# Expert activations: the two-part column sums now cover steps 4 to 47 of the first half, with the additions moved from the Vector engine to GpSimd

A Trainium2 kernel in raw Bass, reviewed for correctness before it was run.

## The reference

~~~python
import jax, jax.numpy as jnp
from jax import lax
import numpy as np
D_MODEL = 1024
BATCH = 1
SEQ = 256
DEPTH = 4
CHUNK = 64
Q_BLOCK = 128
N_MIXERS = 3
N_FOX = (DEPTH + 2) // 3
N_GLA = (DEPTH + 1) // 3
N_HGRN = DEPTH // 3
EPS = 1e-6
FOX_HEADS = 16
FOX_HEAD_DIM = D_MODEL // FOX_HEADS
FOX_IN = 4 * D_MODEL + FOX_HEADS
GLA_HEADS = 4
GLA_DK = D_MODEL // 2 // GLA_HEADS
GLA_DV = D_MODEL // GLA_HEADS
GLA_RANK = 16
GLA_TAU = 16.0
GLA_IN = 2 * GLA_HEADS * GLA_DK + 2 * D_MODEL + GLA_RANK
HGRN_EXPAND = 128
HGRN_HEADS = D_MODEL // HGRN_EXPAND
HGRN_DV = D_MODEL // HGRN_HEADS
HGRN_IN = 4 * D_MODEL
PEER_HEADS = 8
PEER_NKEYS = 128
PEER_EXPERTS = PEER_NKEYS * PEER_NKEYS
PEER_DQ = 256
PEER_TOPK = 16
PEER_TOKEN_BLOCK = 128
kernel_name = "hybrid_fox_gla_hgrn2_peer_trunk"
def rms_norm(x, g):
    xf = x.astype(jnp.float32)
    y = xf * lax.rsqrt(jnp.mean(xf * xf, axis=-1, keepdims=True) + EPS)
    return (y * g.astype(jnp.float32)).astype(x.dtype)
def to_heads(a, n_heads):
    B, T, W = a.shape
    return a.reshape(B, T, n_heads, W // n_heads).transpose(0, 2, 1, 3)
def from_heads(a):
    B, H, T, d = a.shape
    return a.transpose(0, 2, 1, 3).reshape(B, T, H * d)
def forgetting_attention(q, k, v, log_f):
    B, H, T, d = q.shape
    c = jnp.cumsum(log_f, axis=-1)
    scale = d ** -0.5
    outs = []
    for i in range(T // Q_BLOCK):
        lo, hi = i * Q_BLOCK, (i + 1) * Q_BLOCK
        s = jnp.einsum('bhqd,bhkd->bhqk', q[:, :, lo:hi], k[:, :, :hi]).astype(jnp.float32) * scale
        s = s + (c[:, :, lo:hi, None] - c[:, :, None, :hi])
        mask = (lo + jnp.arange(Q_BLOCK))[:, None] >= jnp.arange(hi)[None, :]
        p = jax.nn.softmax(jnp.where(mask, s, -jnp.inf), axis=-1)
        outs.append(jnp.einsum('bhqk,bhkd->bhqd', p.astype(v.dtype), v[:, :, :hi]))
    return jnp.concatenate(outs, axis=2)
def chunked_gated_linear_attention(q, k, v, log_g):
    B, H, T, dk = q.shape
    dv = v.shape[-1]
    n = T // CHUNK
    def to_chunks(a):
        return a.astype(jnp.float32).reshape(B, H, n, CHUNK, a.shape[-1]).transpose(2, 0, 1, 3, 4)
    causal = jnp.tril(jnp.ones((CHUNK, CHUNK), dtype=bool))[:, :, None]
    def step(S, inp):
        qc, kc, vc, gc = inp
        b = jnp.cumsum(gc, axis=2)
        diff = b[:, :, :, None, :] - b[:, :, None, :, :]
        decay = jnp.where(causal, jnp.exp(jnp.where(causal, diff, 0.0)), 0.0)
        scores = jnp.einsum('bhtd,bhsd,bhtsd->bhts', qc, kc, decay)
        o = jnp.einsum('bhts,bhsv->bhtv', scores, vc) + jnp.einsum('bhtd,bhdv->bhtv', qc * jnp.exp(b), S)
        b_end = b[:, :, -1:, :]
        S = S * jnp.exp(b_end[:, :, 0, :, None]) + jnp.einsum('bhsd,bhsv->bhdv', kc * jnp.exp(b_end - b), vc)
        return S, o
    S0 = jnp.zeros((B, H, dk, dv), jnp.float32)
    _, o = lax.scan(step, S0, (to_chunks(q), to_chunks(k), to_chunks(v), to_chunks(log_g)))
    return o.transpose(1, 2, 0, 3, 4).reshape(B, H, T, dv).astype(v.dtype)
def fox_mixer(x, w_in, b_f, q_gain, k_gain, w_out):
    proj = x @ w_in
    q, k, v, g, f = jnp.split(proj, [D_MODEL, 2 * D_MODEL, 3 * D_MODEL, 4 * D_MODEL], axis=-1)
    q = rms_norm(to_heads(q, FOX_HEADS), q_gain)
    k = rms_norm(to_heads(k, FOX_HEADS), k_gain)
    log_f = jax.nn.log_sigmoid((f + b_f).astype(jnp.float32)).transpose(0, 2, 1)
    o = forgetting_attention(q, k, to_heads(v, FOX_HEADS), log_f)
    o = o * jax.nn.sigmoid(to_heads(g, FOX_HEADS))
    return from_heads(o) @ w_out
def gla_mixer(x, w_in, w_up, b_alpha, out_gain, w_out):
    gk = GLA_HEADS * GLA_DK
    proj = x @ w_in
    q, k, v, r, low = jnp.split(proj, [gk, 2 * gk, 2 * gk + D_MODEL, 2 * gk + 2 * D_MODEL], axis=-1)
    log_a = jax.nn.log_sigmoid((low @ w_up + b_alpha).astype(jnp.float32)) / GLA_TAU
    o = chunked_gated_linear_attention(to_heads(q, GLA_HEADS) * (GLA_DK ** -0.5), to_heads(k, GLA_HEADS),
                                       to_heads(v, GLA_HEADS), to_heads(log_a, GLA_HEADS))
    o = rms_norm(o, out_gain[:, None, :]) * jax.nn.silu(to_heads(r, GLA_HEADS))
    return from_heads(o) @ w_out
def hgrn2_mixer(x, w_in, lb, out_gain, w_out):
    proj = x @ w_in
    q, f, i, g = jnp.split(proj, 4, axis=-1)
    gate = lb + (1.0 - lb) * jax.nn.sigmoid(f.astype(jnp.float32))
    k = 1.0 - gate
    o = chunked_gated_linear_attention(to_heads(q, HGRN_HEADS) * (HGRN_EXPAND ** -0.5), to_heads(k, HGRN_HEADS),
                                       to_heads(i, HGRN_HEADS), to_heads(jnp.log(gate), HGRN_HEADS))
    o = rms_norm(o, out_gain[:, None, :]) * jax.nn.silu(to_heads(g, HGRN_HEADS))
    return from_heads(o) @ w_out
def peer_mixer(x, w_q, sub_keys, u, v):
    B, T, D = x.shape
    N = B * T
    xt = x.reshape(N, D)
    q = (xt @ w_q).reshape(N, PEER_HEADS, 2, PEER_DQ // 2)
    s = jnp.einsum('nhpd,hpkd->nhpk', q, sub_keys).astype(jnp.float32)
    s_top, i_top = lax.top_k(s, PEER_TOPK)
    cand = (s_top[:, :, 0, :, None] + s_top[:, :, 1, None, :]).reshape(N, PEER_HEADS, PEER_TOPK * PEER_TOPK)
    cand_idx = (i_top[:, :, 0, :, None] * PEER_NKEYS + i_top[:, :, 1, None, :]).reshape(N, PEER_HEADS, PEER_TOPK * PEER_TOPK)
    best, pos = lax.top_k(cand, PEER_TOPK)
    experts = jnp.take_along_axis(cand_idx, pos, axis=-1)
    gates = jax.nn.softmax(best, axis=-1)
    n_blk = N // PEER_TOKEN_BLOCK
    def apply(args):
        xb, eb, gb = args
        h = jax.nn.gelu(jnp.einsum('tpkd,td->tpk', u[eb], xb).astype(jnp.float32), approximate=False)
        return jnp.einsum('tpk,tpkd->td', (gb * h).astype(v.dtype), v[eb])
    y = lax.map(apply, (xt.reshape(n_blk, PEER_TOKEN_BLOCK, D),
                        experts.reshape(n_blk, PEER_TOKEN_BLOCK, PEER_HEADS, PEER_TOPK),
                        gates.reshape(n_blk, PEER_TOKEN_BLOCK, PEER_HEADS, PEER_TOPK)))
    return y.reshape(B, T, D)
def setup_inputs(seed: int = 0) -> dict:
    key = jax.random.key(seed)
    ks = jax.random.split(key, 24)
    nrm = jax.random.normal
    D = D_MODEL
    f32 = jnp.float32
    return {
        "x": nrm(ks[0], (BATCH, SEQ, D), f32),
        "norm_mix": 1.0 + 0.05 * nrm(ks[1], (DEPTH, D), f32),
        "norm_ffn": 1.0 + 0.05 * nrm(ks[2], (DEPTH, D), f32),
        "fox_w_in": nrm(ks[3], (N_FOX, D, FOX_IN), f32) * D ** -0.5,
        "fox_b_f": 2.0 + 0.5 * nrm(ks[4], (N_FOX, FOX_HEADS), f32),
        "fox_q_gain": 1.0 + 0.05 * nrm(ks[5], (N_FOX, FOX_HEAD_DIM), f32),
        "fox_k_gain": 1.0 + 0.05 * nrm(ks[6], (N_FOX, FOX_HEAD_DIM), f32),
        "fox_w_out": nrm(ks[7], (N_FOX, D, D), f32) * D ** -0.5,
        "gla_w_in": nrm(ks[8], (N_GLA, D, GLA_IN), f32) * D ** -0.5,
        "gla_w_up": nrm(ks[9], (N_GLA, GLA_RANK, GLA_HEADS * GLA_DK), f32) * GLA_RANK ** -0.5,
        "gla_b_alpha": 0.1 * nrm(ks[10], (N_GLA, GLA_HEADS * GLA_DK), f32),
        "gla_out_gain": 1.0 + 0.05 * nrm(ks[11], (N_GLA, GLA_HEADS, GLA_DV), f32),
        "gla_w_out": nrm(ks[12], (N_GLA, D, D), f32) * D ** -0.5,
        "hgrn_w_in": nrm(ks[13], (N_HGRN, D, HGRN_IN), f32) * D ** -0.5,
        "hgrn_lb_logits": 0.5 * nrm(ks[14], (DEPTH, D), f32),
        "hgrn_out_gain": 1.0 + 0.05 * nrm(ks[15], (N_HGRN, HGRN_HEADS, HGRN_DV), f32),
        "hgrn_w_out": nrm(ks[16], (N_HGRN, D, D), f32) * D ** -0.5,
        "peer_w_q": nrm(ks[17], (DEPTH, D, PEER_HEADS * PEER_DQ), f32) * D ** -0.5,
        "peer_sub_keys": nrm(ks[18], (DEPTH, PEER_HEADS, 2, PEER_NKEYS, PEER_DQ // 2), f32) * (PEER_DQ // 2) ** -0.5,
        "peer_u": nrm(ks[19], (DEPTH, PEER_EXPERTS, D), f32) * D ** -0.5,
        "peer_v": nrm(ks[20], (DEPTH, PEER_EXPERTS, D), f32) * (PEER_HEADS * PEER_TOPK) ** -0.5,
    }
def reference(x, norm_mix, norm_ffn, fox_w_in, fox_b_f, fox_q_gain, fox_k_gain, fox_w_out,
              gla_w_in, gla_w_up, gla_b_alpha, gla_out_gain, gla_w_out,
              hgrn_w_in, hgrn_lb_logits, hgrn_out_gain, hgrn_w_out,
              peer_w_q, peer_sub_keys, peer_u, peer_v):
    p = jax.nn.softmax(hgrn_lb_logits.astype(jnp.float32), axis=0)
    lower_bounds = jnp.cumsum(p, axis=0) - p[0:1]
    h = x
    for i in range(DEPTH):
        m, j = i % N_MIXERS, i // N_MIXERS
        hn = rms_norm(h, norm_mix[i])
        if m == 0:
            y = fox_mixer(hn, fox_w_in[j], fox_b_f[j], fox_q_gain[j], fox_k_gain[j], fox_w_out[j])
        elif m == 1:
            y = gla_mixer(hn, gla_w_in[j], gla_w_up[j], gla_b_alpha[j], gla_out_gain[j], gla_w_out[j])
        else:
            y = hgrn2_mixer(hn, hgrn_w_in[j], lower_bounds[i], hgrn_out_gain[j], hgrn_w_out[j])
        h = h + y.astype(h.dtype)
        h = h + peer_mixer(rms_norm(h, norm_ffn[i]), peer_w_q[i], peer_sub_keys[i], peer_u[i], peer_v[i]).astype(h.dtype)
    return h
_drawn_inputs = setup_inputs
def setup_inputs(seed=0):
    import zlib
    import numpy as np
    out = dict(_drawn_inputs(seed))
    spreads = {}
    factors = {'fox_k_gain': 2.739}
    for name, (base, spread) in spreads.items():
        noise = np.random.default_rng([zlib.crc32(name.encode()), seed]).standard_normal(out[name].shape)
        drawn = base * np.exp(spread * noise) if base else spread * noise
        out[name] = __import__('jax').numpy.asarray(drawn.astype(out[name].dtype))
    for name, factor in factors.items():
        out[name] = (out[name] * factor).astype(out[name].dtype)
    return out
~~~

## The kernel before

This version passed the check below.

Parts that the change does not touch are left out, as marked.

~~~python
from contextlib import ExitStack
import numpy as np
import concourse.bass as bass
from concourse import mybir
ALU = mybir.AluOpType
ACT = mybir.ActivationFunctionType
F32 = mybir.dt.float32
F32R = mybir.dt.float32r
U32 = mybir.dt.uint32
BF16 = mybir.dt.bfloat16
F16 = mybir.dt.float16
AX = mybir.AxisListType
P = 128
D = 1024
SEQ = 256
TT = SEQ // P
DC = D // P
DEPTH = 4
EPS = 1e-6
NEG = -1e30
FOX_HEADS, FOX_DH = 16, 64
GLA_HEADS, GLA_DK, GLA_RANK, GLA_TAU = 4, 128, 16, 16.0
HGRN_HEADS = 8
PH, NK, TOPK = 8, 128, 16
GATE_SCALE = 2.0 ** 14
NCH = NK
HALF = NCH // 2
LEVELS = 7
TB = 16
GB = SEQ // TB
GL = 2 * GB + 2
RAW, HI, LO = 4, 4, 2
EARLY = range(4)
LATE = range(4, DC)
HALVES = (range(4), range(4, DC))
FOX_BANKS = (6, 7, 4, 5)
ROW_BANKS = (4, 5, 6, 7)
V_BANKS = (0, 2, 1, 3)
SCORES_AT = 24
ROUTE_SHARE = 1600
SUM_SHARE = 600
EXP_AT = 56
PICKS_AT = 60
CAND_BLOCKS = ((0, 2, 16, 0), (2, 5, 8, 32), (5, 16, 2, 56))
NCAND = 78
U_BANKS = (2, 3, 4, 5)
FIRST_SUMS = (28, 44)
FIRST_PAIRS = (FIRST_SUMS[1] - FIRST_SUMS[0]) // 2
FIRST_BANKS = (6, 7, 4, 5)
QUERY_BANKS = (4, 5, 7)
SUMMED = 2 * PH - 2
KIND = ["fox", "gla", "hgrn", "fox"]
GROUPS = {"fox": 4, "gla": 3, "hgrn": 4}
SMALL = {"fox": 1, "gla": 1, "hgrn": 0}
POWERS = {"fox": 5, "gla": 4, "hgrn": 4}
HEADS = {"fox": FOX_HEADS, "gla": GLA_HEADS, "hgrn": HGRN_HEADS}
HANDED = [(0, 0), (1, 1), (2, 2), (4, 4)]
BANKS = (4, 0)
CORE_BANKS = {"gla": {"decays": 0, "scores": (2, 4), "cross": 6, "values": 7},
              "hgrn": {"decays": 4, "scores": (0, 6), "cross": 2, "values": 3}}
class Plan:
    def __init__(self):
        self.layers = []
        n = ev = tq = gu = fox = pw = 0
        for l, kind in enumerate(KIND):
            L = {"l": l, "kind": kind, "ev": ev, "tq": tq, "gu": gu, "fox": fox, "lin": l - fox, "pw": pw}
# ... lines 67 to 74 left out
            L["u"] = n
            n += NCH
            L["v"] = n
            n += NCH
            L["end"] = n
            ev += 4 * (GROUPS[kind] - (kind == "fox"))
# ... lines 81 to 90 left out
PLAN = Plan()
GATE_AT = (GROUPS["fox"] - 1) * DC
PIECES = 2 * DC
PRM = {}
# ... lines 95 to 99 left out
NPRM = _at
O_P = 0
O_T = 8192
O_XN = 12288
O_LG = 14336
O_MC = 16384
O_MK = O_MC + 9 * P
O_ST = O_MK + 8 * P
O_SK = 20480
O_E = 22528
O_QD = 24576
O_KD = 26624
O_KS = 29696
O_QP = O_LG
O_SM = 30720
O_WUP = 32256
O_QT = 16384
O_CAND = 22528
O_EQ = 24576
O_TMP = 26624
O_RS = 28672
O_DG = {"mix": 29696, "ffn": 22528}
O_RB = {"mix": 28672, "ffn": 22784}
O_XT = 8192
def build(nc, stream, x, prm_d, wup_d, sk_d, out):
    N = PLAN.slabs
    with ExitStack() as ctx:
        def sb(name, shape, dt=F32):
            return ctx.enter_context(nc.sbuf_tensor(name, shape, dt))
        def sem(name):
            return ctx.enter_context(nc.semaphore(name))
# ... lines 131 to 155 left out
        ps = ctx.enter_context(nc.psum_tensor("ps", [P, 8, 512], F32))
# ... lines 157 to 192 left out
        PR = B(O_P, 8192).rearrange("p (t n) -> p t n", t=TT)
        TR = B(O_T, 4096).rearrange("p (c t) -> p c t", t=SEQ)
        XN = B(O_XN, 2048).rearrange("p (t n) -> p t n", t=TT)
        DG = {k: B(o, 2 * P).rearrange("p (t c) -> p t c", t=TT) for k, o in O_DG.items()}
        RB = {k: B(o, SEQ) for k, o in O_RB.items()}
        XT = B(O_XT, DC * SEQ).rearrange("p (c t) -> p c t", t=SEQ)
        MIX_SCALE, FFN_SCALE = sm[:, 4:6], sm[:, 6:8]
        LG = B(O_LG, 2048).rearrange("p (t n) -> p t n", t=TT)
        LFD = B(O_QP + FOX_HEADS * SEQ, 256).rearrange("p (t x) -> p t x", t=TT)
        QGM = B(O_SM + 1024, 2)
        QP = B(O_QP, FOX_HEADS * SEQ).rearrange("p (h t) -> p h t", t=SEQ)
        MC = B(O_MC, 9 * P).rearrange("p (l t) -> p l t", t=P)
        MK = B(O_MK, 8 * P).rearrange("p (l t) -> p l t", t=P)
        EB = B(O_E, 2048).rearrange("p (b l t) -> p b l t", b=2, t=P)
        QD = B(O_QD, 2048).rearrange("p (b l t) -> p b l t", b=2, t=P)
        KD = B(O_KD, 2048).rearrange("p (b l t) -> p b l t", b=2, t=P)
        XS = B(O_ST, 8 * P).rearrange("p (b j t) -> p b j t", b=2, t=P)
        SS = B(O_ST + 4 * P, 4 * P).rearrange("p (b j t) -> p b j t", b=2, t=P)
        CS = B(O_ST + 8 * P, 256).rearrange("p (b t) -> p b t", t=P)
        KS = B(O_KS, 256).rearrange("p (b t) -> p b t", t=P)
        BIG0 = B(O_MC, 256)
        LFT = B(O_SM, 256)
        LFA = B(O_SM + 256, 256)
        LFB = B(O_SM + 512, 256)
        NM = B(O_SM + 800, 32).rearrange("p (h t) -> p h t", t=TT)
        RSUM = B(O_SM + 832, 32).rearrange("p (h t) -> p h t", t=TT)
        RL = B(O_SM + 864, 32).rearrange("p (h t) -> p h t", t=TT)
        QS = B(O_SM + 896, 64)
        QR = B(O_SM + 960, 64)
        PB = B(O_KD, 768).rearrange("p (b s) -> p b s", b=2)
        PTB = B(O_KD + 768, 768).rearrange("p (b s) -> p b s", b=2)
        LOWT = B(O_SM, 256)
        WUP = B(O_WUP, 512)
        LBC = B(O_SM + 1088, 64)
        SCR = B(O_E, 2048)
        SCR2 = B(O_QD, 2048).rearrange("p (t n) -> p t n", t=TT)
        LBR = B(O_KD, 1024)
        OML = B(O_KD + 1024, 1024)
        H = big[:, :].rearrange("p (j t) -> p j t", t=SEQ)
        QT = B(O_QT, 4096).rearrange("p (c t) -> p c t", t=SEQ)
        SK = B(O_SK, 2048)
        CAND = B(O_CAND, PH * NCAND)
        EQ = B(O_EQ, 2048)
        EQH = B(O_EQ, 1024).bitcast(F16)
        TMP = B(O_TMP, 2048).rearrange("p (c k) -> p c k", k=NK)
        VAL = B(O_RS, 256).rearrange("p (c k) -> p c k", k=TOPK)
        IDX = B(O_RS + 256, 256).rearrange("p (c k) -> p c k", k=TOPK)
        IDF = B(O_RS + 512, 128).bitcast(F16).rearrange("p (s k h) -> p s k h", s=2, h=PH)
        BESTS = [B(O_RS + o, 128).rearrange("p (h k) -> p h k", k=TOPK) for o in (768, 2320)]
        POS = B(O_RS + 896, 128).rearrange("p (h k) -> p h k", k=TOPK)
        PAB = B(O_RS + 1024, 256).rearrange("p (s c) -> p s c", s=2)
        PAF = B(O_RS + 1280, 128).bitcast(F16).rearrange("p (s k h) -> p s k h", s=2, h=PH)
        ROUT = [B(O_RS + 1536 + 3 * P * t, 3 * P).rearrange("p (w c) -> p w c", w=3) for t in range(TT)]
        ZS = B(O_RS + 2304, 16)
        EXS = [B(O_RS + o, 128).rearrange("p (h k) -> p h k", k=TOPK) for o in (2448, 2576)]
# ... lines 248 to 264 left out
        def _(sp):
# ... lines 266 to 273 left out
            def load_run(a, b):
# ... lines 275 to 278 left out
                if hi4 > lo4:
                    with sp.Fori(lo4, hi4) as i:
                        for s in range(RAW):
                            load(i * RAW + s, s)
# ... lines 283 to 299 left out
                    n0 = L["in"] + GATE_AT
                    load_run(at, n0)
                    load_half_columns(n0)
                    at = n0 + DC
                else:
                    n0 = L["in"] + (GROUPS[L["kind"]] - 2) * DC
                    load_run(at, n0)
                    load_values_last(n0)
                    at = n0 + 2 * DC
            load_run(at, N)
            for i in range(4):
                tt, w = i % 2, slice(i // 2 * 512, (i // 2 + 1) * 512)
                sp.wait_ge(s_res, 4 * (2 * DEPTH) + i + 1)
                sp.dma_start(out[tt * P:(tt + 1) * P, w], resid[:, tt, w]).then_inc(s_out, 16)
            sp.wait_ge(s_out, 64)
        @block.gpsimd
        def _(pool):
            chain = [0]
            def link(ins):
                chain[0] += 1
                ins.then_inc(s_pc, 1)
                pool.wait_ge(s_pc, chain[0])
            pool.dma_start(prm[:], prm_d).then_inc(s_prm, 16)
            link(nc.gpsimd.memset(ident[:], 0.0))
            nc.gpsimd.affine_select(out=ident[:], in_=ident[:], compare_op=ALU.not_equal, fill=1.0,
                                    base=0, pattern=[[-1, P]], channel_multiplier=1).then_inc(s_const, 1)
            pool.wait_ge(s_const, 1)
            link(nc.gpsimd.memset(minus_half, -0.5))
            link(nc.gpsimd.memset(ones[:], 1.0))
            link(nc.gpsimd.tensor_copy(identb[:], ident[:]))
            link(nc.gpsimd.memset(BIG0, -1.0))
            link(nc.gpsimd.affine_select(out=BIG0[:, 0:P], in_=BIG0[:, 0:P], compare_op=ALU.is_ge, fill=0.0,
                                         base=0, pattern=[[1, P]], channel_multiplier=-1))
            link(nc.gpsimd.tensor_copy(nur[:], BIG0[:, 0:P]))
            link(nc.gpsimd.iota(BIG0[:, P:P + 2 * TOPK], pattern=[[1, TOPK], [0, 2]], base=0, channel_multiplier=0,
                                allow_small_or_imprecise_dtypes=True))
            link(nc.gpsimd.tensor_copy(iap[:].rearrange("p a b -> p (a b)"), BIG0[:, P:P + 2 * TOPK]))
            link(nc.gpsimd.iota(BIG0[:, 0:P], pattern=[[1, P]], base=0, channel_multiplier=0,
                                allow_small_or_imprecise_dtypes=True))
            link(nc.gpsimd.tensor_copy(iota16[:], BIG0[:, 0:P]))
            link(nc.gpsimd.memset(maskb[:], 0.0))
            link(nc.gpsimd.affine_select(out=maskb[:], in_=maskb[:], compare_op=ALU.is_ge, fill=NEG,
                                         base=0, pattern=[[-1, P]], channel_multiplier=1))
            nc.gpsimd.memset(sm[:, 59:60], 0.0).then_inc(s_const, 1)
            def keep(ap, pattern, base, cm):
                link(nc.gpsimd.affine_select(out=ap, in_=ap, compare_op=ALU.is_ge, fill=0.0,
                                             base=base, pattern=pattern, channel_multiplier=cm))
            norms = [0]
            def norm_power(out_, in_):
                norms[0] += 1
                pool.wait_ge(s_ss, norms[0])
                nc.gpsimd.tensor_tensor(out_, in_, minus_half.broadcast_to([P, in_.shape[1]]), ALU.pow).then_inc(s_sq, 1)
            def split_first(n0):
                for n in (n0, n0 + 1):
                    if n:
                        pool.wait_ge(s_lo, n)
                    pool.wait_ge(s_hi, n + 1)
                    if n >= LO:
                        pool.wait_ge(s_used, n - LO + 1)
                    nc.gpsimd.tensor_tensor(lo[:, n % LO, :], raw[:, n % RAW, :], hi[:, n % HI, :],
                                            ALU.subtract).then_inc(s_lo, 1)
            def fox_constants(L):
                qg = PRM["qg"] + L["fox"]
                if L["l"] == 0:
                    pool.wait_ge(s_prm, 16)
                    link(nc.gpsimd.tensor_tensor(esel[:], ident[:, 0:FOX_HEADS], ident[:, 32:32 + FOX_HEADS], ALU.add))
                link(nc.gpsimd.memset(QGM, 0.0))
                link(nc.gpsimd.tensor_scalar(QGM[0:64, 0:1], prm[0:64, qg:qg + 1], FOX_DH ** -0.5, None, ALU.mult))
                nc.gpsimd.tensor_scalar(QGM[64:P, 1:2], prm[64:P, qg:qg + 1], FOX_DH ** -0.5, None,
                                        ALU.mult).then_inc(s_qg, 1)
                pool.wait_ge(s_qg, L["fox"] + 1)
            def linear_constants():
                link(nc.gpsimd.memset(MC, 1.0))
# ... lines 373 to 376 left out
                for l in range(LEVELS):
# ... lines 378 to 388 left out
                    keep(v[:, :, 0, :], blk, h - 1, -1)
                    link(nc.gpsimd.memset(m[:, :, 1, :], 1.0))
                    keep(m[:, :, 1, :], nblk, 0, 1)
                    keep(m[:, :, 1, :], blk, h - 1, -1)
                link(nc.gpsimd.affine_select(out=MK[:, 7, :], in_=MK[:, 7, :], compare_op=ALU.not_equal,
                                             fill=1.0, base=0, pattern=[[-1, P]], channel_multiplier=1))
            for L in PLAN.layers:
# ... lines 396 to 398 left out
                if l:
                    pool.wait_ge(s_wlo, NCH * l)
                if kind == "gla":
                    pool.dma_start(WUP[0:GLA_RANK + 1, :], wup_d).then_inc(s_wup, 16)
                norm_power(MIX_SCALE, sm[:, 2:4])
                pool.dma_start(SK, sk_d[l]).then_inc(s_sk, 16)
                if kind == "fox":
                    fox_constants(L)
                if kind != "fox":
                    linear_constants()
                nc.gpsimd.memset(sm[:, 60:61], 0.0).then_inc(s_mc, 1)
                if kind != "fox":
                    pool.wait_ge(s_mc, l + 1)
                if kind == "fox":
                    norm_power(QR[:, 0:32], QS[:, 0:32])
                    norm_power(QR[:, 32:48], QS[:, 32:48])
                    norm_power(QR[:, 48:64], QS[:, 48:64])
                else:
                    for tt in range(TT):
                        pool.wait_ge(s_used, L["out"] - 2 + tt)
                        nc.gpsimd.tensor_copy(hi[:, L["masks"][tt], :].rearrange("p (l t) -> p l t", t=P),
                                              MC[:, tt:tt + LEVELS + 1, :]).then_inc(s_mr, 1)
                    n, m = 2 * HEADS[kind], 2 * early_heads(L)
                    norm_power(sm[:, 40:40 + m], sm[:, 24:24 + m])
                    norm_power(sm[:, 40 + m:40 + n], sm[:, 24 + m:24 + n])
                split_first(L["wq"])
                norm_power(FFN_SCALE, sm[:, 2:4])
        @block.scalar
        def _(act):
            chain = [0]
            def link(ins):
                chain[0] += 1
                ins.then_inc(s_act, 1)
                act.wait_ge(s_act, chain[0])
            def round_slab(n, base):
                k = base % RAW
                act.wait_ge(s_raw[k], landed(n, base))
                if not (isinstance(n, int) and n < HI):
                    act.wait_ge(s_used, n - HI + 1)
                nc.scalar.copy(hi[:, base % HI, :], raw[:, k, :]).then_inc(s_hi, 1)
            def landed(n, base):
                return 16 * (n // RAW + 1) if isinstance(n, int) else (n + (RAW - base % RAW)) * (16 // RAW)
            def transposed(tau, gain, chunks=range(DC)):
                for c in chunks:
# ... lines 443 to 466 left out
            def project_in(L):
                G = GROUPS[L["kind"]]
# ... lines 469 to 480 left out
            def keys_transposed(L, k):
                H_ = HEADS[L["kind"]]
# ... lines 483 to 550 left out
            def fox(L):
                f = L["fox"]
                b0 = FOX_HEADS * f
                for h in range(FOX_HEADS + 1):
# ... lines 555 to 562 left out
                    if h >= 1:
                        g = h - 1
                        act.wait_ge(s_pt, b0 + g + 1)
                        if g >= 2:
                            act.wait_ge(s_pv, b0 + g - 1)
                        nc.scalar.copy(PTB[:, g % 2, :], ps[:, 2 + g % 2, 0:3 * P]).then_inc(s_pte, 1)
                    if h % 2 == 0 and h < FOX_HEADS:
                        n = L["in"] + GATE_AT + 3 + h // 2
# ... lines 571 to 580 left out
            def linear(L):
# ... lines 582 to 584 left out
                U = 2 * H_
                for u in range(U + 2):
# ... lines 587 to 602 left out
                    if u >= 2 and u % 2 == 0:
                        h = u // 2 - 1
                        act.wait_ge(s_gs, L["gu"] + u)
                        nc.scalar.copy(CS[:, h % 2, :], ps[:, banks["cross"], (h % 2) * P:(h % 2 + 1) * P]).then_inc(s_gc, 1)
                    if u >= 2:
                        w = u - 2
# ... lines 609 to 611 left out
                        nc.scalar.activation(XN[:, tt, h * dv:(h + 1) * dv], o, ACT.Square,
                                             accum_out=sm[:, 8 + w:9 + w])
                        nc.scalar.copy(PR[:, tt, h * dv:(h + 1) * dv], o).then_inc(s_go, 1)
            ab = {"da": 0}
            for L in PLAN.layers:
# ... lines 617 to 642 left out
                for c in range(2 * PH):
# ... lines 644 to 646 left out
                    if c < SUMMED:
                        act.wait_ge(s_used, L["wq"] + c + 1)
                        nc.scalar.copy(QT[:, c, :], ps[:, QUERY_BANKS[c % 3], SEQ:2 * SEQ]).then_inc(s_qc, 1)
                act.wait_ge(s_used, L["wq"] + 2 * PH)
                nc.scalar.copy(QT[:, SUMMED:2 * PH, :].rearrange("p c t -> p (c t)"),
                               ps[:, QUERY_BANKS[SUMMED % 3], :]).then_inc(s_cev, 1)
                n0 = L["u"]
                for q in range(4):
                    act.wait_ge(s_xt, DC * l + 2 * q + 2)
                    nc.scalar.copy(xhi[:, 2 * q:2 * q + 2, :], XT[:, 2 * q:2 * q + 2, :]).then_inc(s_nhi, 1)
                def u_pair(i, s, bank=None):
                    act.wait_ge(s_used, i * 4 + (L["u"] + s + 1))
                    nc.scalar.activation(H[:, bass.ds(i * 4 + (s - 1), 2), :].rearrange("p c t -> p (c t)"),
                                         ps[:, 4 + s // 2 if bank is None else bank, :], ACT.Gelu).then_inc(s_cev, 1)
                def first_low(i, b):
                    act.wait_ge(s_used, i * 4 + (L["u"] + 2 * b + 2))
                    nc.scalar.copy(H[:, NCH - 4 + 2 * b:NCH - 2 + 2 * b, :],
                                   ps[:, FIRST_BANKS[2 * b]:FIRST_BANKS[2 * b] + 2, SEQ:2 * SEQ]).then_inc(s_fc, 1)
                def first_gelu(i, b):
                    act.wait_ge(s_fh, i * 2 + (FIRST_PAIRS * l - FIRST_SUMS[0] // 2 + b + 1))
                    nc.scalar.activation(H[:, bass.ds(i * 4 + 2 * b, 2), :].rearrange("p c t -> p (c t)"),
                                         H[:, NCH - 4 + 2 * b:NCH - 2 + 2 * b, :].rearrange("p c t -> p (c t)"),
                                         ACT.Gelu).then_inc(s_cev, 1)
                def first_sum(i, s, first=False):
                    round_slab(i * 4 + (n0 + s + 2), n0 + s + 2)
                    if s == 1:
                        if not first:
                            first_gelu(i - 1, 1)
                        first_low(i, 0)
                    if s == 3:
                        first_gelu(i, 0)
                        first_low(i, 1)
                def u_steps(j0, j1):
                    with act.Fori(j0 // 4, j1 // 4) as i:
                        for s in range(4):
                            round_slab(i * 4 + (n0 + s + 2), n0 + s + 2)
                            if s % 2:
                                u_pair(i, s)
                def gelu_table():
                    nc.scalar.activation(sm[:, 63:64], ident[:, 0:1], ACT.Gelu)
                gelu_table()
                a, b = FIRST_SUMS
                u_steps(0, a)
                for s in range(4):
                    first_sum(a // 4, s, first=True)
                with act.Fori(a // 4 + 1, b // 4) as i:
                    for s in range(4):
                        first_sum(i, s)
                for j in range(b, b + 4):
                    round_slab(n0 + j + 2, n0 + j + 2)
                    if j == b + 1:
                        first_gelu(b // 4 - 1, 1)
                    if j % 2:
                        u_pair(j // 4, j % 4, 6 - (j - b) // 2)
                u_steps(b + 4, EXP_AT - 4)
                for j in range(EXP_AT - 4, EXP_AT):
                    round_slab(n0 + j + 2, n0 + j + 2)
                    if j == EXP_AT - 1:
                        round_slab(n0 + j + 3, n0 + j + 3)
                    if j % 2:
                        u_pair(j // 4, j % 4)
                round_slab(n0 + EXP_AT + 3, n0 + EXP_AT + 3)
                for tt in range(TT):
                    act.wait_ge(s_ge, TT * l + tt + 1)
                    nc.scalar.activation(EXS[tt], BESTS[tt], ACT.Exp, scale=FFN_SCALE[:, tt:tt + 1]).then_inc(s_gn, 1)
                gelu_table()
                for j in range(EXP_AT, HALF):
                    if j >= EXP_AT + 2:
                        round_slab(n0 + j + 2, n0 + j + 2)
                    if j % 2:
                        u_pair(j // 4, j % 4)
                act.wait_ge(s_hm, GL * l + 2)
                def sum_of(b):
                    return H[:, NCH - 4 + 2 * b:NCH - 2 + 2 * b, :]
                def corrections(i, b):
                    act.wait_ge(s_used, i * 4 + (L["u"] + 2 * b + 2))
                    nc.scalar.copy(sum_of(b), ps[:, U_BANKS[2 * b]:U_BANKS[2 * b] + 2, SEQ:2 * SEQ]).then_inc(s_uc, 1)
                def gelu_sums(i, b):
                    act.wait_ge(s_uh, i * 2 + (HALF // 2 * (l - 1) + b + 1))
                    nc.scalar.activation(H[:, bass.ds(i * 4 + 2 * b, 2), :].rearrange("p c t -> p (c t)"),
                                         sum_of(b).rearrange("p c t -> p (c t)"), ACT.Gelu).then_inc(s_cev, 1)
                def sum_step(i, s, first=False):
# ... lines 729 to 736 left out
                for s in range(4):
                    sum_step(HALF // 4, s, first=True)
                with act.Fori(HALF // 4 + 1, NCH // 4 - 1) as i:
                    for s in range(4):
                        sum_step(i, s)
# ... lines 742 to 745 left out
                def round_w(j, s, wait=True):
                    if wait:
                        act.wait_ge(s_used, j + (n0 - 3))
                    nc.scalar.copy(xhi[:, s, :], chunk(j)).then_inc(s_whi, 1)
                for half in range(2):
                    j0 = half * HALF
# ... lines 752 to 769 left out
        def _(dve):
# ... lines 771 to 792 left out
            def mean_squares(out_, in_, n):
                nc.vector.tensor_scalar(out_, in_, 1.0 / n, EPS, ALU.mult, ALU.add).then_inc(s_ss, 1)
                ab["sq"] += 1
                return ab["sq"]
            def residual(r, n, banks):
                for i in range(4):
# ... lines 799 to 803 left out
                    w = resid[:, tt, nh * 512:(nh + 1) * 512]
                    nc.vector.tensor_tensor(w, ps[:, banks[2 * tt + nh], :], w, ALU.add).then_inc(s_res, 1)
            def row_means(r):
                dve.wait_ge(s_ssa, r + 1)
                ab["rows"] = mean_squares(sm[:, 2:4], sm[:, 0:2], D)
            def scale_diagonals(stage):
# ... lines 810 to 814 left out
                ab["rr"] += 1
            def scale_rows(stage, bank):
                dve.wait_ge(s_rr, ab["rr"])
                link(nc.vector.tensor_copy(RB[stage], ps[:, bank, 0:SEQ]))
# ... lines 819 to 823 left out
            def query_sum(l, c):
                dve.wait_ge(s_qc, SUMMED * l + c + 1)
                nc.vector.tensor_tensor(QT[:, c, :], ps[:, QUERY_BANKS[c % 3], 0:SEQ], QT[:, c, :],
                                        ALU.add).then_inc(s_qs, 1)
            def scaled_low(l, q):
                dve.wait_ge(s_nhi, 4 * l + q + 1)
# ... lines 830 to 999 left out
            def hgrn_bound_rows():
                dve.wait_ge(s_lbr, 1)
                nc.vector.tensor_copy(LBR.rearrange("p (b c) -> p b c", b=2), ps[:, 0:2, :]).then_inc(s_lbc, 1)
                nc.vector.tensor_scalar(OML.rearrange("p (b c) -> p b c", b=2), ps[:, 0:2, :], -1.0, 1.0,
                                        ALU.mult, ALU.add).then_inc(s_lbc, 1)
                dve.wait_ge(s_lbc, 2)
            def hgrn_gates(L, k):
# ... lines 1007 to 1012 left out
                if k in (22, 23):
                    tt = k - 22
                    join()
                    nc.vector.tensor_tensor(SCR2[:, tt, :], SCR2[:, tt, :], LBR, ALU.add).then_inc(s_da, 1)
                    ab["da"] += 1
                if k in (24, 25):
                    tt = k - 24
                    dve.wait_ge(s_da, ab["da"])
                    nc.vector.tensor_scalar(PR[:, tt, D:2 * D], SCR2[:, tt, :], -1.0, 1.0,
                                            ALU.mult, ALU.add).then_inc(s_hk, 1)
            def queries_transposed(L, k):
                for b in {13: (0, 1), 14: (2, 3)}.get(k, ()):
# ... lines 1025 to 1032 left out
            def linear_core(L):
# ... lines 1034 to 1041 left out
                U, UA = 2 * H_, 2 * early_heads(L)
# ... lines 1043 to 1237 left out
            for L in PLAN.layers:
# ... lines 1239 to 1287 left out
                dve.wait_ge(s_lo, L["wq"] + 2)
                for n in range(L["wq"] + 2, L["u"]):
                    k = n - L["wq"]
                    split_slab(n, n)
                    query_sum(l, k - 2)
                    if k == 3:
                        row_means(2 * l + 1)
                    if k == 4:
                        scale_diagonals("ffn")
                    if k == 6:
                        scale_rows("ffn", 6)
                    if 7 <= k < 11:
                        scaled_chunk(l, 2 * k - 14)
                        scaled_chunk(l, 2 * k - 13)
                fed, owed = [L["u"]], [0]
                def first_sum(j):
                    bank = FIRST_BANKS[j % 4]
                    dve.wait_ge(s_fc, FIRST_PAIRS * l + (j - FIRST_SUMS[0]) // 2 + 1)
                    v = H[:, NCH - 4 + j % 4:NCH - 2 + j % 4, :]
                    nc.vector.tensor_tensor(v, ps[:, bank:bank + 2, 0:SEQ], v, ALU.add).then_inc(s_fh, 1)
                def feed():
                    split_slab(fed[0], fed[0])
                    fed[0] += 1
                    j = fed[0] - L["u"] - 4
                    if FIRST_SUMS[0] <= j < FIRST_SUMS[1] and j % 2 == 0:
                        first_sum(j)
                        owed[0] += SUM_SHARE
                def spend(ns):
                    owed[0] += ns
                    while owed[0] >= ROUTE_SHARE and fed[0] <= L["u"] + HALF:
                        owed[0] -= ROUTE_SHARE
                        feed()
                feed()
                for q in range(4):
                    scaled_low(l, q)
                feed()
                for tt in range(TT):
                    route(L, tt, spend)
                while fed[0] < L["u"] + EXP_AT + 2:
                    feed()
                for tt in range(TT):
                    gate(L, tt)
                while fed[0] < L["u"] + PICKS_AT + 2:
                    feed()
                g0 = GL * l
# ... lines 1333 to 1343 left out
                gated(0, 2 * GB * l)
                while fed[0] <= L["u"] + HALF:
                    feed()
                for half in range(2):
                    n0 = (L["u"] + HALF, L["v"])[half]
                    at, eq = g0 + half * GB, 2 * GB * l + half * GB
                    if half == 1:
                        split_w(0, NCH * l + 1, 0)
                    def sums(n, b):
                        dve.wait_ge(s_uc, n)
                        w = H[:, NCH - 4 + b:NCH - 2 + b, :]
                        nc.vector.tensor_tensor(w, ps[:, U_BANKS[b]:U_BANKS[b] + 2, 0:SEQ], w, ALU.add).then_inc(s_uh, 1)
                    def g_step(i, s, k):
                        first, last = isinstance(k, int) and k < 4, isinstance(k, int) and k >= HALF - 4
# ... lines 1358 to 1377 left out
                n0 = L["v"] + HALF
                dve.wait_ge(s_wlo, NCH * l + HALF)
                split_w(HALF, NCH * l + HALF + 1, 0)
                def v_step(i, s, k):
# ... lines 1382 to 1387 left out
        def _(pe):
            def product(out_, lh, ll, rh, rl, start, stop):
                nc.tensor.matmul(out_, lh, rh, start=start, stop=False)
                nc.tensor.matmul(out_, lh, rl, start=False, stop=False)
                return nc.tensor.matmul(out_, ll, rh, start=False, stop=stop)
            def row_step(n, base, c, bank, start, stop, tau=None, banks=None, free=()):
                if tau is not None:
                    pe.wait_ge(s_xlo, DC * tau + c + 1)
# ... lines 1396 to 1406 left out
            def col_step(n, base, out_, tau=None, freed=(), pairs=None):
# ... lines 1408 to 1418 left out
                ins.then_inc(s_used, 1)
            def sum_col_step(n, base, bank, freed=(), tau=None):
                pe.wait_ge(s_lo, n + 1)
                for c in range(DC):
# ... lines 1423 to 1443 left out
            def resid_transposed(r, tt, chunks, added):
                pe.wait_ge(s_res, 4 * r + added)
                for c in chunks:
                    ins = tile_transposed(c, tt, resid[:, tt, :])
                    if tt == 1:
                        ins.then_inc(s_tp, 1)
            def scale_spread(stage, bank):
                for tt in range(TT):
                    ins = nc.tensor.matmul(ps[:, bank, tt * P:(tt + 1) * P], ones[:].broadcast_to([P, P]),
# ... lines 1453 to 1659 left out
            def linear(L):
# ... lines 1661 to 1664 left out
                U = 2 * H_
# ... lines 1666 to 1736 left out
            for L in PLAN.layers:
# ... lines 1738 to 1746 left out
                for c in range(2 * PH):
                    if 3 <= c <= SUMMED:
                        pe.wait_ge(s_qs, SUMMED * l + c - 2)
                    n, bank = L["wq"] + c, QUERY_BANKS[min(c, SUMMED) % 3]
                    if c < SUMMED:
                        sum_col_step(n, n, bank, tau=3 * l + 2 if c == 0 else None)
                    else:
                        col_step(n, n, ps[:, bank, (c % 2) * SEQ:(c % 2 + 1) * SEQ])
                    if c == 4:
                        pe.wait_ge(s_dg, 2 * l + 2 - (l > 1))
# ... lines 1757 to 1759 left out
                n0 = L["u"]
                def u_steps(j0, j1):
                    with pe.Fori(j0 // 4, j1 // 4) as i:
                        for s in range(4):
                            if s % 2 == 0:
                                pe.wait_ge(s_cev, i * 2 + (c0 + s // 2 - 1))
                            col_step(i * 4 + (n0 + s), n0 + s, ps[:, 4 + s // 2, (s % 2) * SEQ:(s % 2 + 1) * SEQ])
                def first_sum(i, s):
                    if s % 2 == 0:
                        pe.wait_ge(s_cev, i * 2 + (c0 + s // 2 - 1))
                    sum_col_step(i * 4 + (n0 + s), n0 + s, FIRST_BANKS[s])
                def sum_step(i, s, first=False, last=False):
                    if s == 2 and first:
                        pe.wait_ge(s_cev, c0 + HALF // 2)
                    if s % 2 == 0 and not first:
                        pe.wait_ge(s_uh, i * 2 + (HALF // 2 * (l - 1) + s // 2 - 1))
                    sum_col_step(i * 4 + (n0 + s), n0 + s, U_BANKS[s], (0, 1) if last and s == 3 else ())
                    if s == 0:
                        g_product(i, 2 * GB * l - GB, GL * l - GB)
                for j in range(4):
                    if j == 2:
                        pe.wait_ge(s_cev, c0)
                    col_step(n0 + j, n0 + j, ps[:, 4 + j // 2, (j % 2) * SEQ:(j % 2 + 1) * SEQ],
                             pairs=4 * l if j == 0 else None)
                u_steps(4, SCORES_AT)
                pe.wait_ge(s_rt, 3 * (TT * l + 1))
                key_scores(L, 1)
                a, b = FIRST_SUMS
                u_steps(SCORES_AT, a)
                with pe.Fori(a // 4, b // 4) as i:
                    for s in range(4):
                        first_sum(i, s)
                for j in range(b, b + 4):
                    s = j - b
                    if s % 2 == 0:
                        pe.wait_ge(s_cev, j // 2 + c0 - 1)
                    col_step(n0 + j, n0 + j, ps[:, 6 - s // 2, (s % 2) * SEQ:(s % 2 + 1) * SEQ])
                u_steps(b + 4, PICKS_AT)
                pe.wait_ge(s_route, TT * (l + 1))
                for w in range(3):
                    for tt in range(TT):
                        o = (w % 2) * SEQ + tt * P
                        ins = nc.tensor.transpose(ps[:, 6 + w // 2, o:o + P], ROUT[tt][:, w, :], ident[:])
                    if w:
                        ins.then_inc(s_g, 1)
                u_steps(PICKS_AT, HALF)
                for s in range(4):
                    sum_step(HALF // 4, s, first=True)
                with pe.Fori(HALF // 4 + 1, NCH // 4 - 1) as i:
                    for s in range(4):
                        sum_step(i, s)
                for s in range(4):
                    sum_step(NCH // 4 - 1, s, last=True)
                for half in range(2):
                    n0 = L["v"] + half * HALF
                    def v_step(i, s, k):
                        pe.wait_ge(s_wlo, k + (NCH * l + half * HALF + 1))
                        if half == 1 and isinstance(k, int) and k == HALF - 1:
                            last_step(k + n0, s, V_BANKS, 2 * l + 2 if l < DEPTH - 1 else None)
                            return
                        row_step(k + n0, n0 + s, s, None, isinstance(k, int) and half == 0 and k == 0, False, None, V_BANKS)
                        if half == 0 and s == 0:
                            g_product(i, 2 * GB * l + GB, GL * l + GB)
                    steps(pe, HALF, v_step, first=half == 0)
def slabs_of_rows(w):
    n = w.shape[1] // D
    return w.reshape(DC, P, n, D).transpose(2, 0, 1, 3).reshape(n * DC, P, D)
def slabs_of_columns(w):
    n = w.shape[1] // P
# ... lines 1829 to 1831 left out
def kernel(x, norm_mix, norm_ffn, fox_w_in, fox_b_f, fox_q_gain, fox_k_gain, fox_w_out,
# ... lines 1833 to 1870 left out
    aps = {k: nc.dram_tensor(f"in_{k}", a.shape, F32, kind="ExternalInput").ap() for k, a in arrays.items()}
    out = nc.dram_tensor("out_0", (SEQ, D), F32, kind="ExternalOutput").ap()
# ... lines 1873 to 1876 left out
~~~

## The change

The cheaper `sum_col_step` product leaves a main part and a correction part in the two halves of a PSUM bank, and it is now used for steps 4 to 47 instead of 28 to 43. ScalarE copies both parts of a pair of banks into a scratch area at the end of `H`, GpSimd adds them there, and ScalarE applies Gelu into the final rows. This takes the additions off the Vector engine, which is busy with routing, so `SUM_SHARE` goes away. PE keeps the switch to the second token tile's key scores at step 24, between two loops of sums.

~~~diff
--- before.py
+++ after.py
@@ -37,15 +37,14 @@
 ROW_BANKS = (4, 5, 6, 7)
 V_BANKS = (0, 2, 1, 3)
 SCORES_AT = 24
 ROUTE_SHARE = 1600
-SUM_SHARE = 600
 EXP_AT = 56
 PICKS_AT = 60
 CAND_BLOCKS = ((0, 2, 16, 0), (2, 5, 8, 32), (5, 16, 2, 56))
 NCAND = 78
 U_BANKS = (2, 3, 4, 5)
-FIRST_SUMS = (28, 44)
+FIRST_SUMS = (4, 48)
 FIRST_PAIRS = (FIRST_SUMS[1] - FIRST_SUMS[0]) // 2
 FIRST_BANKS = (6, 7, 4, 5)
 QUERY_BANKS = (4, 5, 7)
 SUMMED = 2 * PH - 2
@@ -311,8 +310,10 @@
                 tt, w = i % 2, slice(i // 2 * 512, (i // 2 + 1) * 512)
                 sp.wait_ge(s_res, 4 * (2 * DEPTH) + i + 1)
                 sp.dma_start(out[tt * P:(tt + 1) * P, w], resid[:, tt, w]).then_inc(s_out, 16)
             sp.wait_ge(s_out, 64)
+        def parts(b):
+            return H[:, NCH - 8 + 4 * b:NCH - 4 + 4 * b, :].rearrange("p (k a) t -> p k a t", a=2)
         @block.gpsimd
         def _(pool):
             chain = [0]
             def link(ins):
@@ -422,8 +423,12 @@
                     norm_power(sm[:, 40:40 + m], sm[:, 24:24 + m])
                     norm_power(sm[:, 40 + m:40 + n], sm[:, 24 + m:24 + n])
                 split_first(L["wq"])
                 norm_power(FFN_SCALE, sm[:, 2:4])
+                for w in range(FIRST_PAIRS):
+                    pool.wait_ge(s_fc, FIRST_PAIRS * l + w + 1)
+                    nc.gpsimd.tensor_tensor(parts(w % 2)[:, :, 0, :], parts(w % 2)[:, :, 0, :], parts(w % 2)[:, :, 1, :],
+                                            ALU.add).then_inc(s_fh, 1)
         @block.scalar
         def _(act):
             chain = [0]
             def link(ins):
@@ -659,14 +664,13 @@
                     nc.scalar.activation(H[:, bass.ds(i * 4 + (s - 1), 2), :].rearrange("p c t -> p (c t)"),
                                          ps[:, 4 + s // 2 if bank is None else bank, :], ACT.Gelu).then_inc(s_cev, 1)
                 def first_low(i, b):
                     act.wait_ge(s_used, i * 4 + (L["u"] + 2 * b + 2))
-                    nc.scalar.copy(H[:, NCH - 4 + 2 * b:NCH - 2 + 2 * b, :],
-                                   ps[:, FIRST_BANKS[2 * b]:FIRST_BANKS[2 * b] + 2, SEQ:2 * SEQ]).then_inc(s_fc, 1)
+                    nc.scalar.copy(parts(b).rearrange("p k a t -> p k (a t)"),
+                                   ps[:, FIRST_BANKS[2 * b]:FIRST_BANKS[2 * b] + 2, :]).then_inc(s_fc, 1)
                 def first_gelu(i, b):
                     act.wait_ge(s_fh, i * 2 + (FIRST_PAIRS * l - FIRST_SUMS[0] // 2 + b + 1))
-                    nc.scalar.activation(H[:, bass.ds(i * 4 + 2 * b, 2), :].rearrange("p c t -> p (c t)"),
-                                         H[:, NCH - 4 + 2 * b:NCH - 2 + 2 * b, :].rearrange("p c t -> p (c t)"),
+                    nc.scalar.activation(H[:, bass.ds(i * 4 + 2 * b, 2), :], parts(b)[:, :, 0, :],
                                          ACT.Gelu).then_inc(s_cev, 1)
                 def first_sum(i, s, first=False):
                     round_slab(i * 4 + (n0 + s + 2), n0 + s + 2)
                     if s == 1:
@@ -697,9 +701,10 @@
                     if j == b + 1:
                         first_gelu(b // 4 - 1, 1)
                     if j % 2:
                         u_pair(j // 4, j % 4, 6 - (j - b) // 2)
-                u_steps(b + 4, EXP_AT - 4)
+                if b + 8 < EXP_AT:
+                    u_steps(b + 4, EXP_AT - 4)
                 for j in range(EXP_AT - 4, EXP_AT):
                     round_slab(n0 + j + 2, n0 + j + 2)
                     if j == EXP_AT - 1:
                         round_slab(n0 + j + 3, n0 + j + 3)
@@ -1299,20 +1304,11 @@
                     if 7 <= k < 11:
                         scaled_chunk(l, 2 * k - 14)
                         scaled_chunk(l, 2 * k - 13)
                 fed, owed = [L["u"]], [0]
-                def first_sum(j):
-                    bank = FIRST_BANKS[j % 4]
-                    dve.wait_ge(s_fc, FIRST_PAIRS * l + (j - FIRST_SUMS[0]) // 2 + 1)
-                    v = H[:, NCH - 4 + j % 4:NCH - 2 + j % 4, :]
-                    nc.vector.tensor_tensor(v, ps[:, bank:bank + 2, 0:SEQ], v, ALU.add).then_inc(s_fh, 1)
                 def feed():
                     split_slab(fed[0], fed[0])
                     fed[0] += 1
-                    j = fed[0] - L["u"] - 4
-                    if FIRST_SUMS[0] <= j < FIRST_SUMS[1] and j % 2 == 0:
-                        first_sum(j)
-                        owed[0] += SUM_SHARE
                 def spend(ns):
                     owed[0] += ns
                     while owed[0] >= ROUTE_SHARE and fed[0] <= L["u"] + HALF:
                         owed[0] -= ROUTE_SHARE
@@ -1780,14 +1776,17 @@
                     if j == 2:
                         pe.wait_ge(s_cev, c0)
                     col_step(n0 + j, n0 + j, ps[:, 4 + j // 2, (j % 2) * SEQ:(j % 2 + 1) * SEQ],
                              pairs=4 * l if j == 0 else None)
-                u_steps(4, SCORES_AT)
+                a, b = FIRST_SUMS
+                if a > 4:
+                    u_steps(4, a)
+                with pe.Fori(a // 4, SCORES_AT // 4) as i:
+                    for s in range(4):
+                        first_sum(i, s)
                 pe.wait_ge(s_rt, 3 * (TT * l + 1))
                 key_scores(L, 1)
-                a, b = FIRST_SUMS
-                u_steps(SCORES_AT, a)
-                with pe.Fori(a // 4, b // 4) as i:
+                with pe.Fori(SCORES_AT // 4, b // 4) as i:
                     for s in range(4):
                         first_sum(i, s)
                 for j in range(b, b + 4):
                     s = j - b
~~~

## The check

The check is the build for the chip, then a run in the instruction-level simulator with its race detector on. The run must end, and the outputs must be finite and agree with the reference within bounds. The ways it can end:

A. it passes
B. a data race: two accesses to the same memory (SBUF, PSUM or DRAM) that nothing orders, a PSUM bank conflict among them
C. a semaphore race: a wait that different increments can meet, or an increment or clear that is not ordered with a wait and can change what the wait sees
D. deadlock or hang: instructions wait on each other for ever, whether the build finds the cycle, the simulator stops, or the run times out
E. NaN or inf turns up in an output or on the way
F. wrong values: finite, but they differ from the reference by more than the check allows
G. a read of memory that was never written or still holds another tile's data, or an access out of bounds
H. the build refuses the kernel: no space, an operand or instruction that the hardware rules do not allow, or a check of the builder such as low-precision accumulation
I. the chip stops the program with an error

## The review, before the run

**Semaphore counts.** `FIRST_PAIRS` is now 22.
- ScalarE raises `s_fc` 22 times a layer: two in the peeled trip i=1 and twenty over i=2..11. GpSimd loops 22 times and raises `s_fh` 22 times.
- `first_gelu(1, 0)` waits for 2 + 22l − 2 + 1 = 22l + 1, which is the first addition. The last one, `first_gelu(11, 1)` at j=49, waits for 22l + 22. These agree.

**PSUM banks.** These are safe.
- Step 4 writes bank 6 after `s_cev` ≥ c0+1. Step 6 reuses bank 4 after c0+2, when both pairs from steps 0 to 3 have left banks 4 and 5.
- Step 48 takes bank 6 after c0+23, which includes pair 44/45. Step 50 takes bank 5 after c0+24.
- `s_cev` still follows copy, addition and Gelu, so it covers the bank read. GpSimd touches only SBUF, as the Trainium skill's page "PSUM — Partial Sum Buffer" requires.

**Step coverage.**
- ScalarE runs 0–3, 4–47, 48–51, then 52–55. The guard `b + 8 < EXP_AT` is 56 < 56, so the empty loop is skipped.
- PE runs 0–3, 4–23, scores, 24–47, 48–51, 52–59. Nothing is lost.

**Scratch reuse between trips.** `first_gelu(i-1, 0)` waited for GpSimd's addition, and `first_low(i, 0)` follows `first_gelu(i-1, 1)`, whose wait on `s_fh` rests on the `s_fc` of `first_low(i-1, 1)`, issued after `first_gelu(i-1, 0)`. `parts(1)` follows the same pattern. Safe.

**Shapes.** `parts(b)` is [P, 2, 2, 256]. Merging (a t) gives [P, 2, 512], which matches the two banks. The Gelu reads and writes [P, 2, 256]. Safe.

**Scratch addresses: the least trusted place.** The old scratch was `H[:, NCH - 4 ...]`, chunks 124–127, columns 31744–32767 of `big`. The new `parts(0)` is `H[:, NCH - 8 + 4 * b:...]`, chunks 120–123, columns 30720–31743. The routing area starts at `O_RS = 28672` in the same buffer: the `B()` map ends at `O_WUP` + 512 = 32768, exactly 128 × 256. From its offsets:
- `ROUT[1]`: 28672 + 1536 + 384 = 30592 to 30976. Planes 1 and 2 fill chunk 120 from 30720.
- `ZS`: 30976 to 30992.
- `BESTS[1]`: 28672 + 2320 = 30992 to 31120, in chunk 121.
- `EXS`: 31120 to 31376, in chunks 121 and 122.

The old scratch began 368 columns past the end of this area. The new one lies on top of it.

**Are the lifetimes disjoint?** `EXS` is written by ScalarE at step 56, and `ZS` presumably in `gate`. Both come after the last first-half sum.

`BESTS[1]` must be complete before the `s_ge` wait, so it comes from `route(L, 1, spend)`. That route needs the scores PE makes at step 24. With a feed every 1600 ns and a route of roughly 35–40 µs, it covers about steps 25 to 50. The second-level maxima should fall near step 40, and the picks in `ROUT[1]` somewhat later. ScalarE writes chunks 120–123 every four steps up to step 45.

**Does anything order them?**
- A DVE feed of slab f−1 waits for ScalarE's rounding at step f−3. ScalarE's copy at step j waits only for `s_used` of slab j, hence for DVE's feed of that slab.
- A routing write between feeds f−1 and f is therefore unordered with ScalarE's work in steps f−3 to f−1, and with GpSimd's additions for them.
- The `BESTS[1]` writes probably spread over several feeds, so one falls beside a `first_low(i, 0)` or a GpSimd read of chunk 121. No semaphore ties routing to `s_fc` or `s_fh` now that DVE's `first_sum` is gone.
- The Trainium skill's "Trainium Architecture — The Big Picture" says that engines run in parallel and only semaphores order them.

The detector should report this first. Without it, later copies would replace best scores with partial sums, giving wrong gates for the second token tile.

**Numerics.** For steps 28 to 43 the same two fp32 parts are added, on another engine; steps 4 to 27 and 44 to 47 now use that product and addition too. No concern.

Chances: A 5%, B 73%, C 2%, D 4%, E 2%, F 11%, G 1%, H 1%, I 1%.

Forecast: B

## The result

The version failed with a data race.

~~~text
RaceCondition: Single-core race (core 0)
WRITE(big) without proper synchronization with prior op READ(big) which is DVE instruction #387, but this WRITE is only synchronized with DVE instructions through #374.
Prior Instruction I-5411 : DVE TensorTensor wait:S[s_dve]>=172 out=[dt.float32@big_set+29440:[[32768, 128], [1, 128]]] in=[dt.float32@big_set+29440:[[32768, 128], [1, 128]], dt.float32@big_set+30976:[[32768, 128], [1, 8], [0, 16]]] op=AluOpType.subtract  update:S[s_ge]++1
Current Instruction I-1497 : ACT TensorCopy wait:S[s_used]>=R[Activation_tmp_1494] out=[dt.float32@big_set+30720:[[32768, 128], [1, 1024]]] in=[dt.float32@ps_set+3072:[[4096, 128], [1, 1024]]]  update:S[s_fc]++1
~~~

## The repair

A later version passed the same check. Against the failing version:

~~~diff
--- before.py
+++ after.py
@@ -306,19 +306,19 @@
                     load_values_last(n0)
                     at = n0 + 2 * DC
             load_run(at, N)
             for i in range(4):
                 tt, w = i % 2, slice(i // 2 * 512, (i // 2 + 1) * 512)
                 sp.wait_ge(s_res, 4 * (2 * DEPTH) + i + 1)
                 sp.dma_start(out[tt * P:(tt + 1) * P, w], resid[:, tt, w]).then_inc(s_out, 16)
             sp.wait_ge(s_out, 64)
         def parts(b):
-            return H[:, NCH - 8 + 4 * b:NCH - 4 + 4 * b, :].rearrange("p (k a) t -> p k a t", a=2)
+            return H[:, HALF - 8 + 4 * b:HALF - 4 + 4 * b, :].rearrange("p (k a) t -> p k a t", a=2)
         @block.gpsimd
         def _(pool):
             chain = [0]
             def link(ins):
                 chain[0] += 1
                 ins.then_inc(s_pc, 1)
                 pool.wait_ge(s_pc, chain[0])
             pool.dma_start(prm[:], prm_d).then_inc(s_prm, 16)
             link(nc.gpsimd.memset(ident[:], 0.0))
~~~

## Why

**What the message names.**
- The current instruction writes `big_set+30720`, 1024 wide, from `ps_set+3072`. Column 3072 is bank 6, so this is the `nc.scalar.copy` in `first_low(i, 0)`: banks 6 and 7 into `parts(0)`. Its wait holds a register value, so it belongs to the `Fori` loop and not to the peeled trip. The message does not say which trip.
- The prior instruction subtracts, in place at 29440, a value read at 30976 as eight columns broadcast sixteen wide. 29440 is `O_RS + 768`, which is `BESTS[0]`. 30976 is `O_RS + 2304`, which is `ZS`. The instruction raises `s_ge`, so it prepares the Exp of the first token tile.

**The arithmetic.** `parts(b)` starts at chunk `NCH - 8 + 4 * b`.
- For b=0 that is chunks 120–123, columns 30720–31743. `ROUT[1]` (30592–30976), `ZS` (30976–30992), `BESTS[1]` (30992–31120) and `EXS` (31120–31376) reach into or lie in that range.
- `parts(1)`, columns 31744–32767, is clear of these four. The old scratch, `H[:, NCH - 4 ...]`, also began at 31744.
- The new scratch needs twice the room because both parts are copied out. It grew downward into the routing area.

**Why nothing orders them.** The copy waits only on `act.wait_ge(s_used, ...)`. Through PE that reaches Vector work as far as #374, the last the tool credits. The read is #387. In the lines shown, `s_ge` is awaited on ScalarE only before the Exp activations, after all 22 copies of the layer. The removed `first_sum` on the Vector engine used to wait on `s_fc`; GpSimd now does.

The subtraction should lie in a `route` call, and `BESTS[0]` points to `route(L, 0, spend)`. In `gate` it would follow the feed of slab u+57, which ScalarE rounds only at step 55, after its last copy. This assumes that `split_slab`, whose body is left out, waits for the rounding.

**The repair.** Its single changed line is the cure: `HALF - 8 + 4 * b` puts the scratch in chunks 56–63, columns 14336–16383.
- This ends exactly where `O_QT = 16384` begins and lies above `XT` (8192–10240).
- The mixer-stage buffers there (`LG`, `QP`) belong to an earlier stage.
- The chunks' own Gelu rows come from `u_pair` at steps 57 to 63, which waits on `s_used` of those steps, and PE runs step 50 and later only after the `s_cev` of the last `first_gelu`, at j=49. That Gelu has waited for GpSimd's last addition.

The shared bytes are gone, and no wait was added to quiet the checker. The repaired version passed the check.

**Not settled.** The tool's message names one race. Whether `BESTS[1]`, `ROUT[1]` or GpSimd's additions would also be reported, and how far the outputs would be off, was not run.

## On a chip

Harm is possible on a chip: in the reported order the read came first, but nothing fixes that order, and a copy landing between the write of `ZS` and its read, or on `BESTS[1]` or `ROUT[1]` while they are live, would replace routing data with partial sums. This rests on the column arithmetic in the code and on the Trainium skill's "Trainium Architecture — The Big Picture", which calls unsynchronised concurrent access to one memory a real hazard. No chip run is shown.

## The review in hindsight

The forecast was right, and so were the place and the mechanism. The deciding step was to turn `NCH - 8 + 4 * b` into columns 30720–31743 and lay the offsets of the `O_RS` area beside them, then to find that ScalarE's copy waits only on `s_used`.

One step was wrong as to `ZS`: "`ZS` presumably in `gate`. Both come after the last first-half sum." The tool shows `ZS` being read in the subtraction for the first token tile, unordered with a first-half copy. That was the collision reported, not the `BESTS[1]` one the review expected from the second tile.

The bodies of `route` and `gate` are left out, so the line of the read could not be seen. One visible fact still spoke against dismissing `ZS`. Both `route` calls come before the feeds that lead to `gate`, so tile 0's routing can also run beside sums that now start at step 4.

For `route(L, 1, spend)`, the 1600 ns share and the scores at step 24 are in the code, but the length of 35–40 µs and the steps derived from it rested on nothing shown, and the verdict did not need them.

## What to carry to other kernels

When a scratch area carved by index from a large shared buffer grows, convert its new range to raw columns and compare it with every named offset in that buffer, both ends included. For each overlap, find the semaphore that orders the two engines. When work moves to another engine, list the waits that leave with it, and do not call an overlapping buffer dead on a guess about which left-out function uses it.
